# A change to a kernel

A Trainium2 kernel in Tile for eight cores. Each change is traced through the code before it is run; then its result is given, and at the end why.

## The inputs

From the reference program:

~~~python
D_MODEL = 1024
BATCH = 1
SEQ = 512
DEPTH = 1
POOL_WINDOWS = (2, 4, 8, 16)
POOL_GROUPS = len(POOL_WINDOWS)
POOL_WIDTH = D_MODEL
POOL_GROUP = POOL_WIDTH // POOL_GROUPS
SGU_CHUNK = 128
SGU_WIDTH = D_MODEL
SGU_HEADS = 8
SGU_HEAD_DIM = SGU_WIDTH // SGU_HEADS
N_BRANCHES = 2
IN_WIDTH = POOL_WIDTH + 2 * SGU_WIDTH + N_BRANCHES * D_MODEL
D_FF = 2816
CONV_WIDTH = 3
PLE_DIM = 256
EPS = 1e-6
kernel_name = "hybrid_pool_sgu_convffn_ple"
_drawn_inputs = setup_float32
def setup_float32(seed: int = 0) -> dict:
    key = jax.random.key(0)
    ks = jax.random.split(key, 24)
    f32 = jnp.float32
    L, D = DEPTH, D_MODEL
    def nrm(k, shape, scale):
        return jax.random.normal(k, shape, f32) * scale
    def gain(k, shape):
        return 1.0 + 0.05 * jax.random.normal(k, shape, f32)
    return {
        "x": nrm(ks[0], (BATCH, SEQ, D), 1.0),
        "p": nrm(ks[1], (DEPTH, BATCH, SEQ, PLE_DIM), 1.0),
        "mix_norm": gain(ks[2], (L, D)),
        "w_in": nrm(ks[3], (L, D, IN_WIDTH), D ** -0.5),
        "w_pool": nrm(ks[4], (L, POOL_GROUPS, POOL_GROUP, POOL_GROUP), POOL_GROUP ** -0.5),
        "pool_scale": gain(ks[5], (L, POOL_WIDTH)),
        "sgu_norm": gain(ks[6], (L, SGU_WIDTH)),
        "w_spatial": nrm(ks[7], (L, SGU_HEADS, SGU_CHUNK, SGU_CHUNK), 0.5 * SGU_CHUNK ** -0.5),
        "b_spatial": gain(ks[8], (L, SGU_HEADS, SGU_CHUNK)),
        "w_branch_a": nrm(ks[9], (L, POOL_WIDTH, D), POOL_WIDTH ** -0.5),
        "w_branch_b": nrm(ks[10], (L, SGU_WIDTH, D), SGU_WIDTH ** -0.5),
        "w_out": nrm(ks[11], (L, D, D), D ** -0.5),
        "ffn_norm": gain(ks[12], (L, D)),
        "w_up": nrm(ks[13], (L, D, 2 * D_FF), D ** -0.5),
        "conv_w": nrm(ks[14], (L, CONV_WIDTH, 2 * D_FF), CONV_WIDTH ** -0.5),
        "conv_b": nrm(ks[15], (L, 2 * D_FF), 0.02),
        "w_down": nrm(ks[16], (L, D_FF, D), D_FF ** -0.5),
        "ple_norm": gain(ks[17], (L, D)),
        "w_ple_gate": nrm(ks[18], (L, D, D), D ** -0.5),
        "w_ple": nrm(ks[19], (L, PLE_DIM, D), PLE_DIM ** -0.5),
        "final_norm": gain(ks[20], (D,)),
    }
def setup_float32(seed=0):
    import zlib
    import numpy as np
    out = dict(_drawn_inputs(seed))
    spreads = {}
    factors = {'sgu_norm': 22.593,
     'b_spatial': 3.796,
     'conv_b': 4.319,
     'ple_norm': 74.622,
     'pool_scale': 4.297,
     'ffn_norm': 3.277}
    for name, (base, spread) in spreads.items():
        noise = np.random.default_rng([zlib.crc32(name.encode()), seed]).standard_normal(out[name].shape)
        drawn = base * np.exp(spread * noise) if base else spread * noise
        out[name] = __import__('jax').numpy.asarray(drawn.astype(out[name].dtype))
    for name, factor in factors.items():
        out[name] = (out[name] * factor).astype(out[name].dtype)
    return out
def setup_inputs():
    return {k: jnp.asarray(v).astype(jnp.bfloat16) for k, v in setup_float32(0).items()}
~~~

## The kernel

This version passes the check below. Parts that the changes do not touch are left out, as marked.

~~~python
from contextlib import ExitStack
import numpy as np
import ml_dtypes
from concourse import mybir
import concourse.bass as bass
from concourse.libnrt import logical_to_physical_core_id, get_dma_mask_from_physical, PhysicalAddress
ALL = ("core_a", "core_b", "hbm")
def input_shard_spec():
    pair = ("core_a", "core_b")
    return {
        "x": (None, "hbm", None),
        "p": (None, None, ALL, None),
        "w_pool": (None, pair, None, None),
        "pool_scale": (None, pair),
        "sgu_norm": (None, pair),
        "w_spatial": (None, pair, None, None),
        "b_spatial": (None, pair, None),
        "w_branch_a": (None, None, "hbm"),
        "w_branch_b": (None, None, "hbm"),
        "w_out": (None, None, "hbm"),
        "w_down": (None, ALL, None),
    }
# ... lines 23 to 42 left out
def kernel(tc, ins, outs):
    nc = tc.nc
    bf = mybir.dt.bfloat16
    f32 = mybir.dt.float32
    i32 = mybir.dt.int32
    AF = mybir.ActivationFunctionType
    OP = mybir.AluOpType
    AX = mybir.AxisListType
    G = [list(range(8))]
    ds = bass.ds
    EPS = 1e-6
    tab_d = nc.inline_tensor(core_tables(), name="core_tab")
    id_d = nc.inline_tensor(np.eye(128, dtype=ml_dtypes.bfloat16), name="ident_tab")
    with tc.sbuf_pool(name="sb", bufs=1) as sb, tc.psum_pool(name="ps", bufs=8) as ps, ExitStack() as stack:
        def T(shape, dt, name, tag=None, bufs=None):
            return sb.tile(shape, dt, name=name, tag=tag or name, bufs=bufs)
        def P(shape, dt, name):
            return ps.tile(shape, dt, name=name, tag="bank")
# ... lines 61 to 68 left out
        drcv = [T([128, 8, 2, 64], bf, "drcv%d" % i) for i in range(4)]
        oall = T([64, 8, 1024], bf, "oall")
        received = [xh, xo, vall, rab, grc, *mp, *xall, s1all, *drcv, oall]
        cc = stack.enter_context(tc.collective(replica_groups=G, shared_outs=[t[:] for t in received], sems=len(received)))
        sems = list(cc.sems)
        stack.enter_context(tc.manual_schedule())
        def arms():
            for arm in tc.SwitchCoreId([mybir.EngineType.Pool], n=512):
                lg = arm.logical
                def send(out, in_, recv, to):
                    dst = logical_to_physical_core_id((lg - lg % 8 + to) % 128, arm.node_id_4, trn_type="TRN2")
                    mask = get_dma_mask_from_physical(arm.pa.phys, dst)
                    cc.remote_dma(out, in_, remote_sem=recv, pid=PhysicalAddress.from_phys(dst).pnc,
                                  routing_id=arm.pa.rid, dma_engine_mask=mask)
                    return bin(mask).count("1")
                yield lg % 8, send
        def to_partner(out, in_):
            recv = sems.pop()
            for me, send in arms():
                n = send(out, in_, recv, me ^ 1)
            return lambda: cc.wait_inc(recv, n, acquire=[out])
        def bcast(out, in_, **pattern):
            recv = sems.pop()
            inc = cc.remote_dma_broadcast_einops(out, in_, remote_sem=recv, **pattern)
            return lambda: cc.wait_inc(recv, inc, acquire=[out])
        def after(load, inst):
            tc.add_manual_dep(load.ins, inst.ins.name,
                              mybir.DependencyInfo(mybir.DependencyClass.Sync, mybir.DependencyReason.DATA),
                              reason="load order")
            return load
        xs = T([128, 2, 1024], bf, "xs")
        ident = T([128, 128], bf, "ident")
# ... lines 101 to 106 left out
        pid = nc.sync.partition_id()
# ... lines 108 to 110 left out
        wp = T([128, 8, 256], bf, "wp")
# ... lines 112 to 115 left out
        w_gate_v = ins["w_in"][0].rearrange("(k p) (s h c) -> p k s h c", p=128, s=5, h=2)
        tab = T([128, 296], bf, "tab")
        wpool = T([128, 2, 256], bf, "wpool")
        for w, off in ((wv, 2048), (wp, 0), (wu, 1024)):
            nc.sync.dma_start(out=w[:], in_=w_in_v[:, :, ds(off + tg * 256, 256)])
        nc.sync.dma_start(out=tab[:], in_=tab_d[ds(pid, 1), :, :].rearrange("a p c -> p (a c)"))
        nc.sync.dma_start(out=wpool[:], in_=ins["w_pool"][0, 0].rearrange("(i p) c -> p i c", p=128))
        ws = T([128, 2, 128], bf, "ws")
        nc.gpsimd.dma_start(out=ws[:], in_=ins["w_spatial"][0].rearrange("h t s -> t h s"))
# ... lines 125 to 129 left out
        nc.gpsimd.affine_select(out=tril[:], in_=tril[:], compare_op=OP.is_ge, fill=0.0, base=0,
                                pattern=[[1, 128]], channel_multiplier=-1)
        recv = sems.pop()
        for me, send in arms():
            g, a = me // 2, me % 2
            rows = xs[(g % 2) * 64:(g % 2) * 64 + 64, g // 2, :]
            n = send(xh[:], xs[112:128, 1, :], recv, me ^ 1)
            n += send(xo[a * 64:(a + 1) * 64, :], rows[:, (1 - a) * 512:(2 - a) * 512], recv, me ^ 1)
            n += send(xo[a * 64:(a + 1) * 64, :], rows[:, a * 512:(a + 1) * 512], recv, me)
        cc.wait_inc(recv, n, acquire=[xh[:], xo[:]])
        vrow = T([28, 128], bf, "vrow")
        for i, n in enumerate(("ffn_norm", "ple_norm", "final_norm")):
# ... lines 142 to 148 left out
        ones = T([128, 128], bf, "ones")
# ... lines 150 to 153 left out
        nc.vector.memset(epst[:], EPS)
        def warm(n, w=128):
            q = P([128, 128], f32, "warm")
            for _ in range(n):
                nc.tensor.matmul(q[:, 0:w], lhsT=ones[:], rhs=ones[:, 0:w], start=True, stop=True)
        def rsqrt_steps(out, x, tag):
            sh = list(x.shape)
            a = T(sh, f32, tag + "_a")
            b = T(sh, f32, tag + "_b")
            v = nc.vector
            yield v.tensor_scalar(a[:].bitcast(i32), x[:].bitcast(i32), 1, None, op0=OP.logical_shift_right)
            yield v.tensor_scalar(out[:].bitcast(i32), a[:].bitcast(i32), -1.0, float(0x5F3759DF), op0=OP.mult, op1=OP.add)
            for _ in range(2):
                yield v.tensor_tensor(b[:], out[:], out[:], op=OP.mult)
                yield v.scalar_tensor_tensor(b[:], b[:], -0.5, x[:], op0=OP.mult, op1=OP.mult)
                yield v.scalar_tensor_tensor(out[:], b[:], 1.5, out[:], op0=OP.add, op1=OP.mult)
        def rsqrt(out, x, tag):
            for _ in rsqrt_steps(out, x, tag):
                pass
        warm(22)
        xT = T([128, 8, 272], bf, "xT")
        junk = T([128, 1024], bf, "junk")
        junk2 = T([128, 1024], bf, "junk2")
        KD = 5
# ... lines 178 to 180 left out
        gmix = T([128, 8], f32, "gmix")
        for t in range(2):
            xp = P([128, 8, 128], bf, "xp")
            for k in range(8):
                nc.tensor.transpose(xp[:, k, :], xs[:, t, k * 128:(k + 1) * 128], ident[:])
            if t == 0:
                mps = P([128, 8], bf, "mps")
                nc.tensor.transpose(mps[:], mrow[:], ident[0:8, 0:8])
                nc.vector.tensor_copy(gmix[:], mps[:])
            nc.vector.tensor_tensor(xT[:, 0:KD, t * 128:(t + 1) * 128], xp[:, 0:KD, :],
# ... lines 191 to 194 left out
        nc.vector.tensor_scalar(ms[:], ss[:], 1.0 / 1024, EPS, op0=OP.mult, op1=OP.add)
        r = T([128, 2], f32, "r")
        rsqrt(r, ms, "r")
        identf = T([128, 128], f32, "identf")
        nc.vector.tensor_copy(identf[:], ident[:])
        def ztok(w, nm):
            q = P([128, 2, 256], f32, nm)
            for t in range(2):
                for k in range(8):
                    nc.tensor.matmul(q[:, t, :], lhsT=xT[:, k, t * 128:(t + 1) * 128], rhs=w[:, k, :],
                                     start=(k == 0), stop=(k == 7))
            return q
        vg = T([128, 2, 256], bf, "vg")
        vss = T([128, 2], f32, "vss")
        dg = T([128, 4, 128], f32, "dg")
        vq = ztok(wv, "vq")
        for t in range(2):
            nc.vector.tensor_scalar(dg[:, t, :], identf[:], r[:, t:t + 1], None, op0=OP.mult)
        for t in range(2):
            gel = nc.scalar.activation(vg[:, t, :], vq[:, t, :], AF.Gelu, scale=r[:, t:t + 1])
            nc.vector.scalar_tensor_tensor(junk2[:, 0:256], vg[:, t, :], 1.0, vg[:, t, :], op0=OP.mult, op1=OP.mult,
                                           accum_out=vss[:, t:t + 1])
        vsnd = T([128, 8, 2], f32, "vsnd")
# ... lines 218 to 227 left out
        w_bb = T([128, 8, 512], bf, "w_bb")
        def load_branch(n, w):
            v = ins[n][0].rearrange("(k p) c -> p k c", p=128)
            return [nc.sync.dma_start(out=w[:, h * 4:h * 4 + 4, :], in_=v[:, h * 4:h * 4 + 4, :]) for h in range(2)]
# ... lines 232 to 237 left out
        nc.scalar.activation(junk[0:16, :], xh[:], AF.Square, accum_out=ssh[:])
        def zc(w, nm, between=None):
            q = P([128, 2, 256], f32, nm)
            for j in range(2):
                for k in range(8):
                    nc.tensor.matmul(q[:, j, :], lhsT=w[:, k, j], rhs=xT[:, k, 0:256], start=(k == 0), stop=(k == 7))
                if j == 0 and between:
                    between()
            return q
        def scaled(q, nm):
            z = T([128, 2, 256], f32, nm + "_s", tag="zc", bufs=2)
            last = nc.vector.tensor_tensor(z[:], q[:], rb[:].unsqueeze(1).to_broadcast([128, 2, 256]), op=OP.mult)
            return z, last
        hp = P([128, 8, 16], bf, "hp")
        for k in range(8):
            nc.tensor.transpose(hp[:, k, :], xh[:, k * 128:(k + 1) * 128], ident[0:16, 0:16])
        uq = zc(wu[:].rearrange("p k (j c) -> p k j c", j=2), "uq")
        wsp = P([128, 2, 128], bf, "wsp")
        wsT = T([128, 2, 128], bf, "wsT")
        for j in range(2):
            nc.tensor.transpose(wsp[:, j, :], ws[:, j, :], ident[:])
        zq = ztok(wp, "zq")
        nc.vector.tensor_tensor(xT[:, :, 256:272], hp[:], gmix[:].unsqueeze(2).to_broadcast([128, 8, 16]), op=OP.mult)
        uz, _ = scaled(uq, "uz")
        u = T([128, 2, 256], bf, "u")
        nc.scalar.activation(u[:], uz[:], AF.Gelu)
        nc.vector.tensor_tensor(wsT[:], wsp[:], tril[:].unsqueeze(1).to_broadcast([128, 2, 128]), op=OP.mult)
        vsum = T([128, 2], f32, "vsum")
        msh = T([16, 1], f32, "msh")
        rv = T([128, 2], f32, "rv")
        rh = T([16, 1], f32, "rh")
        nc.vector.tensor_reduce(vsum[:], vall[:].rearrange("p r f -> p f r"), axis=AX.X, op=OP.add)
        nc.vector.tensor_scalar(msh[:], ssh[:], 1.0 / 1024, EPS, op0=OP.mult, op1=OP.add)
        nc.vector.tensor_scalar(vsum[:], vsum[:], 1.0 / 1024, EPS, op0=OP.mult, op1=OP.add)
        for _ in zip(rsqrt_steps(rv, vsum, "rv"), rsqrt_steps(rh, msh, "rh")):
            pass
        vn = T([128, 2, 256], bf, "vn")
        for t in range(2):
            nc.vector.tensor_scalar(vn[:, t, :], vg[:, t, :], rv[:, t:t + 1], None, op0=OP.mult)
        sab = T([128, 8, 4, 64], bf, "sab")
        sabv = sab[:].rearrange("p (g h) x i -> p h x g i", h=2)
        mx = P([128, 2, 256], f32, "mx")
        for j in range(2):
# ... lines 281 to 285 left out
        vcol = T([128, 28], f32, "vcol")
        nc.scalar.activation(vcol[:], vps[:], AF.Copy)
        gffn, gple, gfin = (vcol[:, i * 8:i * 8 + 8] for i in range(3))
        zhq = P([16, 256], f32, "zhq")
        for k in range(8):
            nc.tensor.matmul(zhq[:], lhsT=xT[:, k, 256:272], rhs=wp[:, k, :], start=(k == 0), stop=(k == 7))
        zpool = T([128, 2, 256], bf, "zpool")
        zh = T([16, 256], bf, "zh")
        for t in range(2):
            nc.vector.tensor_scalar(zpool[:, t, :], zq[:, t, :], r[:, t:t + 1], None, op0=OP.mult)
        mxs = T([128, 2, 256], f32, "mxs")
        for j in range(2):
            nc.vector.scalar_tensor_tensor(
                mxs[:, j, :].rearrange("p (n t) -> p n t", n=2), mx[:, j, :].rearrange("p (n t) -> p n t", n=2),
                vcol[:, 26 + j:27 + j], bsp[:, j, :].unsqueeze(1).to_broadcast([128, 2, 128]), op0=OP.mult, op1=OP.add)
        nc.vector.tensor_scalar(zh[:], zhq[:], rh[:, 0:1], None, op0=OP.mult)
        nc.vector.tensor_tensor(sabv[:, 0, 2:4], mxs[:].rearrange("p j (g i) -> p j g i", i=64),
                                u[:].rearrange("p j (g i) -> p j g i", i=64), op=OP.mult)
        pT = P([128, 2, 256], f32, "pT")
# ... lines 305 to 313 left out
        goutv = gout[:].rearrange("p (g h) k i -> p k h g i", h=2)
        aq = P([128, 2, 256], f32, "aq")
        def pool_mm():
            for j in range(2):
                for i in range(2):
                    nc.tensor.matmul(aq[:, j, :], lhsT=wpool[:, i, j * 128:(j + 1) * 128], rhs=pTs[:, i, :],
                                     start=(i == 0), stop=(i == 1))
        gaq = zc(wga, "gaq", pool_mm)
        aev = [nc.scalar.activation(sabv[:, 0, j], aq[:, j, :].rearrange("p (g i) -> p g i", i=64), AF.Copy,
                                    scale=vcol[:, 24 + j:25 + j]) for j in range(2)]
        nc.vector.tensor_copy(sabv[:, 1], sabv[:, 0])
        after(load_branch("w_branch_b", w_bb)[0], aev[0])
        bcast(rab[:], sab[:], rearrange="R p S x i -> S p R x i")()
        gaz, _ = scaled(gaq, "gaz")
        nc.scalar.activation(goutv[:, 0], gaz[:].rearrange("p h (g i) -> p h g i", i=64), AF.Tanh, scale=0.5)
        gbq = zc(wgb, "gbq")
        gbz, gb_done = scaled(gbq, "gbz")
        nc.scalar.activation(goutv[:, 1], gbz[:].rearrange("p h (g i) -> p h g i", i=64), AF.Tanh, scale=0.5)
        bcast(grc[:], gout[:], rearrange="R p S k i -> S p R k i")()
        w_o = T([128, 8, 512], bf, "w_o")
        for i, h in enumerate((th, 1 - th)):
# ... lines 335 to 343 left out
        rabv = rab[:].rearrange("p (q a) x i -> p q x a i", a=2)
        def branch(w, br, nm):
            q = P([128, 4, 128], f32, nm)
            for kh in range(2):
                for n in range(4):
                    for k in range(kh * 4, kh * 4 + 4):
                        nc.tensor.matmul(q[:, n, :], lhsT=w[:, k, n * 128:(n + 1) * 128],
                                         rhs=rabv[:, k // 2, br * 2 + k % 2], start=(kh == n == k == 0), stop=(n == 3 and k == 7))
            return q
        gk = grc[:].rearrange("p (q a) k i -> p q k a i", a=2)
        def v4(x):
            return x.rearrange("p q (a i) -> p q a i", a=2)
        ya = branch(w_ba, 0, "ya")
        yb = branch(w_bb, 1, "yb")
        ma = T([128, 4, 128], f32, "ma")
        nc.vector.scalar_tensor_tensor(v4(ma[:]), gk[:, :, 0], 1.0, v4(ya[:]), op0=OP.add, op1=OP.mult)
# ... lines 360 to 363 left out
            nc.vector.scalar_tensor_tensor(v4(mb[:, s, :]), gk[:, s, 1], 1.0, v4(yb[:, s, :]), op0=OP.add, op1=OP.mult)
            mo_done = nc.vector.tensor_tensor(mo[i][:], ma[:, s, :], mb[:, s, :], op=OP.add)
            to_partner(mp[i][:], mo[i][:])()
        w_up = T([128, 2, 2, 2, 2, 352], bf, "w_up")
        upv = ins["w_up"][0].rearrange("(h i j p) (s c) -> p i h j s c", p=128, h=2, i=2, s=2)
        def load_up(i, h, gate=None):
            for j in range(2):
                ld = nc.sync.dma_start(out=w_up[:, i, h, j], in_=upv[:, i, h, j, :, ds(pid * 352, 352)])
                if j == 0 and gate is not None:
                    after(ld, gate)
        load_up(0, 0, mo_done)
        load_up(0, 1)
        oq = [P([128, 2, 128], f32, "oq%d" % i) for i in range(2)]
        x1 = [T([128, 2, 128], bf, "x1_%d" % i) for i in range(2)]
        sq1 = T([128, 4, 128], bf, "sq1")
        def out_mm(i, ks):
            for k in ks:
                src = (mo if k < 4 else mp)[(k % 4) // 2]
                for n in range(2):
                    c = (i * 2 + n) * 128
                    nc.tensor.matmul(oq[i][:, n, :], lhsT=w_o[:, k, c:c + 128], rhs=src[:, k % 2, :],
                                     start=(k == n == 0), stop=(n == 1 and k == 7))
        for i in range(2):
            out_mm(i, range(4))
        for i in range(2):
            out_mm(i, range(4, 8))
            x1i = nc.vector.scalar_tensor_tensor(x1[i][:], oq[i][:], 0.5, xoT[:, 2 * i:2 * i + 2, :], op0=OP.mult, op1=OP.add)
            nc.scalar.activation(sq1[:, 2 * i:2 * i + 2, :], x1[i][:], AF.Square)
            bcast(xall[i][:], x1[i][:].rearrange("p j t -> p (j t)"), repeat="R p f -> S p R f")()
            load_up(1, i, x1i)
        st1 = P([128, 1], f32, "st1")
        for k in range(4):
            nc.tensor.matmul(st1[:], lhsT=sq1[:, k, :], rhs=ones[:, 0:1], start=(k == 0), stop=(k == 3))
        s1 = T([128, 1], f32, "s1")
        nc.vector.tensor_copy(s1[:], st1[:])
        bcast(s1all[:], s1[:], repeat="R p f -> S p R f")()
        crow = T([8, 352], bf, "crow")
        nc.sync.dma_start(out=crow[0:6, :], in_=ins["conv_w"][0].rearrange("k (h c) -> (k h) c", h=2)[:, ds(pid * 352, 352)])
        nc.sync.dma_start(out=crow[6:8, :], in_=ins["conv_b"][0].rearrange("(h c) -> h c", h=2)[:, ds(pid * 352, 352)])
        pm = T([64, 256], bf, "pm")
        nc.sync.dma_start(out=pm[:], in_=ins["p"][0, 0])
        w_dn = T([128, 3, 1024], bf, "w_dn")
        nc.sync.dma_start(out=w_dn[:, 0:2, :], in_=ins["w_down"][0, 0:256, :].rearrange("(k p) c -> p k c", p=128))
        nc.sync.dma_start(out=w_dn[0:96, 2, :], in_=ins["w_down"][0, 256:352, :])
        xres = T([128, 8, 64], bf, "xres")
# ... lines 409 to 415 left out
        w_g = T([128, 8, 1024], bf, "w_g")
        gv = ins["w_ple_gate"][0].rearrange("(k p) c -> p k c", p=128)
        for h in range(2):
            nc.sync.dma_start(out=w_g[:, :, h * 512:(h + 1) * 512], in_=gv[:, :, h * 512:(h + 1) * 512])
        for h in range(2):
            for j in range(2):
                k = h * 4 + j
                nc.vector.tensor_scalar(w_up[:, 0, h, j], w_up[:, 0, h, j], gffn[:, k:k + 1], None, op0=OP.mult)
        def up_mm(q, j, s, i):
            n = 128 if j < 2 else 96
            for h in range(2):
                for jj in range(2):
                    nc.tensor.matmul(q[0:n].rearrange("p (a g i) -> p a g i", a=2, g=4),
                                     lhsT=w_up[:, i, h, jj, s, j * 128:j * 128 + n],
                                     rhs=xall[i][:].rearrange("p (g h) (j a i) -> p h j a g i", h=2, j=2, a=2)[:, h, jj],
                                     start=(i == h == jj == 0), stop=(i == h == jj == 1))
        uq = {(j, s): P([128, 512], f32, "uq%d%d" % (j, s)) for j in range(2) for s in range(2)}
        warm(20)
        for j in range(2):
            for s in range(2):
                up_mm(uq[j, s], j, s, 0)
        ms1 = T([128, 4], f32, "ms1")
        sv = s1all[:].rearrange("p (g h) f -> p g (h f)", h=2)
        nc.vector.tensor_tensor(ms1[:], sv[:, :, 0], sv[:, :, 1], op=OP.add)
        nc.vector.tensor_scalar(ms1[:], ms1[:], 1.0 / 1024, EPS, op0=OP.mult, op1=OP.add)
        r1 = T([128, 4], f32, "r1")
        rsqrt(r1, ms1, "r1")
        for g in range(4):
            nc.vector.tensor_scalar(dg[:, g, :], identf[:], r1[:, g:g + 1], None, op0=OP.mult)
        r1q = P([128, 2, 4, 64], f32, "r1q")
        for g in range(4):
            nc.tensor.matmul(r1q[:, :, g, :], lhsT=onesf[:], rhs=dg[:, g, :], start=True, stop=True)
        r1b = T([128, 512], f32, "r1b")
        nc.scalar.activation(r1b[:], r1q[:].rearrange("p a g i -> p (a g i)"), AF.Copy)
        for h in range(2):
            for j in range(2):
                k = h * 4 + 2 + j
                if j == 0:
                    nc.scalar.activation(w_up[:, 1, h, j], w_up[:, 1, h, j], AF.Copy, scale=gffn[:, k:k + 1])
                else:
                    nc.vector.tensor_scalar(w_up[:, 1, h, j], w_up[:, 1, h, j], gffn[:, k:k + 1], None, op0=OP.mult)
        cps = P([128, 3, 8], bf, "cps")
        for j in range(3):
            n = 128 if j < 2 else 96
            nc.tensor.transpose(cps[0:n, j, :], crow[:, j * 128:j * 128 + n], ident[0:8, 0:8])
        cv = T([128, 3, 8], f32, "cv")
        nc.scalar.activation(cv[:, 0:2, :], cps[:, 0:2, :], AF.Copy)
        nc.scalar.activation(cv[0:96, 2, :], cps[0:96, 2, :], AF.Copy)
        fT = T([128, 3, 512], bf, "fT")
        tiles = [(j, s) for j in range(3) for s in range(2)]
        ups, cs, gs = {}, {}, {}
        def rows(i):
            return 128 if tiles[i][0] < 2 else 96
        def scale_up(i, q):
            n = rows(i)
            ups[i] = sb.tile([128, 512], f32, name="up", bufs=3)
            nc.vector.tensor_tensor(ups[i][0:n], q[0:n], r1b[0:n], op=OP.mult)
        def tap2(i):
            n, (j, s) = rows(i), tiles[i]
            cs[i] = sb.tile([128, 512], f32, name="c", bufs=3)
            nc.scalar.activation(cs[i][0:n], ups[i][0:n], AF.Identity, scale=cv[0:n, j, 4 + s:5 + s], bias=cv[0:n, j, 6 + s:7 + s])
        def taps(i):
            n, (j, s) = rows(i), tiles[i]
            for tap, d in ((2, 1), (0, 2)):
                nc.vector.scalar_tensor_tensor(cs[i][0:n, d:], ups[i][0:n, 0:512 - d], cv[0:n, j, tap + s:tap + s + 1],
                                               cs[i][0:n, d:], op0=OP.mult, op1=OP.add)
        upb = T([128, 2, 514], bf, "upb")
        nc.vector.memset(upb[:, :, 0:2], 0.0)
        dgc = T([96, 2, 3, 96], bf, "dgc")
        for s in range(2):
            for tap in range(3):
                nc.scalar.activation(dgc[:, s, tap, :], ident[0:96, 0:96], AF.Copy,
                                     scale=cv[0:96, 2, 2 * tap + s:2 * tap + s + 1])
        def diag_taps(s):
            q = P([128, 512], f32, "cq%d" % s)
            for tap in range(3):
                nc.tensor.matmul(q[0:96], lhsT=dgc[:, s, tap, :], rhs=upb[0:96, s, tap:tap + 512],
                                 start=(tap == 0), stop=(tap == 2))
            return q
        def gelu(i):
            gs[i] = sb.tile([128, 512], f32, name="g", bufs=2)
            nc.scalar.activation(gs[i][0:rows(i)], cs[i][0:rows(i)], AF.Gelu)
        def product(i, eng):
            n, j = rows(i), tiles[i][0]
            eng.tensor_tensor(fT[0:n, j, :], gs[i - 1][0:n], cs[i][0:n], op=OP.mult)
        for i in range(4):
            up_mm(uq[tiles[i]], *tiles[i], 1)
        for i in (4, 5):
            uq[tiles[i]] = P([128, 512], f32, "uq%d" % i)
# ... lines 505 to 520 left out
        gs[4] = sb.tile([128, 512], f32, name="g", bufs=2)
# ... lines 522 to 533 left out
        pl, gz, gt, x3 = (tail[:, i] for i in range(4))
        nc.scalar.activation(pl[:], plq[:], AF.Copy, scale=0.5)
        def bc(g, i=0, n=8):
            return g[:, i:i + n].unsqueeze(2).to_broadcast([128, n, 64])
        HV = (slice(0, 4), slice(4, 8))
        dsnds = T([128, 4, 8, 2, 64], bf, "dsnd", tag="w_ba")
        sq2 = T([128, 8, 64], bf, "sq2")
        h3 = T([128, 8, 64], bf, "h3")
        dq = {}
        def down(c, js):
            for j in js:
                n = 128 if j < 2 else 96
                nc.tensor.matmul(dq[c][:], lhsT=w_dn[0:n, j, c * 128:(c + 1) * 128], rhs=fT[0:n, j, :],
                                 start=(j == 0), stop=(j == 2))
        ND = 5
# ... lines 549 to 562 left out
            else:
                nc.scalar.activation(dsnds[:, c // 2, :, c % 2, :], src, AF.Copy)
        nc.scalar.preload_act_table(AF.Sqrt)
        x2 = [P([128, 4, 64], f32, "x2_%d" % i) for i in range(2)]
        gq = [P([128, 4, 64], f32, "gq%d" % i) for i in range(2)]
        st2 = P([128, 64], f32, "st2")
        warm(12)
        for i in range(4):
            c = slice(2 * i, 2 * i + 2)
            xi = x2[i // 2][:, (i % 2) * 2:(i % 2) * 2 + 2, :]
            nc.tensor.matmul(xi, lhsT=ident[:], rhs=xres[:, c, :], start=True, stop=False)
            for rr in range(8):
                nc.tensor.matmul(xi, lhsT=ident[:], rhs=drcv[i][:, rr], start=False, stop=(rr == 7))
            nc.vector.tensor_tensor(h3[:, c, :], xi, bc(gple, 2 * i, 2), op=OP.mult)
            nc.scalar.activation(sq2[:, c, :], xi, AF.Square)
            if i % 2:
                if i == 3:
                    for k in range(8):
                        nc.tensor.matmul(st2[:], lhsT=ones[:], rhs=sq2[:, k, :], start=(k == 0), stop=(k == 7))
                for n in range(8):
                    for k in range(2 * i - 2, 2 * i + 2):
                        nc.tensor.matmul(gq[n // 4][:, n % 4, :], lhsT=w_g[:, k, n * 128:(n + 1) * 128], rhs=h3[:, k, :],
                                         start=(n % 4 == k == 0), stop=(n % 4 == 3 and k == 7))
        sd2 = T([128, 64], f32, "sd2")
        nc.scalar.activation(sd2[:], st2[:], AF.Sqrt, scale=1.0 / 1024, bias=epst[:])
        nc.scalar.preload_act_table(AF.Tanh)
# ... lines 589 to 595 left out
        nc.scalar.preload_act_table(AF.Sqrt)
        for i in range(2):
            nc.vector.scalar_tensor_tensor(x3[:, HV[i], :], gt[:, HV[i], :], 1.0, pl[:, HV[i], :], op0=OP.add, op1=OP.mult)
            nc.vector.tensor_tensor(x3[:, HV[i], :], x3[:, HV[i], :], x2[i][:], op=OP.add)
            nc.scalar.activation(sq3[:, HV[i], :], x3[:, HV[i], :], AF.Square)
            nc.gpsimd.tensor_tensor(x3g[:, HV[i], :], x3[:, HV[i], :], bc(gfin, 4 * i, 4), op=OP.mult)
        st3 = P([64, 1], f32, "st3")
# ... lines 603 to 608 left out
        os_ = T([64, 1024], bf, "os_")
# ... lines 610 to 614 left out
            ops.append(q[:].rearrange("p k c -> p (k c)"))
        nc.vector.tensor_scalar(os_[:, 0:512], ops[0], rs3[:, 0:1], None, op0=OP.mult)
        nc.scalar.activation(os_[:, 512:1024], ops[1], AF.Copy, scale=rs3[:, 0:1])
        bcast(oall[:], os_[:], repeat="R p f -> S p R f")()
        nc.sync.dma_start(out=outs[0][0].rearrange("(r p) c -> p r c", p=64), in_=oall[:])
~~~

## The check

Each version is built for the chip and then run in the instruction-level simulator with its race detector on. The run must end, and the outputs must be finite and agree with the reference within bounds. A version can fail by a data race, a semaphore race, a deadlock, NaN or inf, wrong values, a read of memory that it has not written, or a refusal by the build. The simulator fills memory that was never written with NaN and refuses most reads of bytes that still belong to an earlier tile. Tile gives a tile its slot at its first write; tiles of one tag take their slots in the order in which the code first writes them, while other ready work may be reordered; a deadlock over slots is found when the kernel is built.

## Change 1, to the kernel above

~~~diff
--- before.py
+++ after.py
@@ -75,16 +75,19 @@
         def arms():
             for arm in tc.SwitchCoreId([mybir.EngineType.Pool], n=512):
                 lg = arm.logical
+                def phys(rank):
+                    return logical_to_physical_core_id((lg - lg % 8 + rank) % 128, arm.node_id_4, trn_type="TRN2")
                 def send(out, in_, recv, to):
-                    dst = logical_to_physical_core_id((lg - lg % 8 + to) % 128, arm.node_id_4, trn_type="TRN2")
+                    dst = phys(to)
                     mask = get_dma_mask_from_physical(arm.pa.phys, dst)
                     cc.remote_dma(out, in_, remote_sem=recv, pid=PhysicalAddress.from_phys(dst).pnc,
                                   routing_id=arm.pa.rid, dma_engine_mask=mask)
                     return bin(mask).count("1")
-                yield lg % 8, send
+                total = sum(bin(get_dma_mask_from_physical(phys(q), phys(0))).count("1") for q in range(8))
+                yield lg % 8, send, total
         def to_partner(out, in_):
             recv = sems.pop()
-            for me, send in arms():
+            for me, send, _ in arms():
                 n = send(out, in_, recv, me ^ 1)
             return lambda: cc.wait_inc(recv, n, acquire=[out])
         def bcast(out, in_, **pattern):
@@ -116,9 +119,13 @@
         w_gate_v = ins["w_in"][0].rearrange("(k p) (s h c) -> p k s h c", p=128, s=5, h=2)
         tab = T([128, 296], bf, "tab")
         wpool = T([128, 2, 256], bf, "wpool")
+        crow = T([8, 352], bf, "crow")
         for w, off in ((wv, 2048), (wp, 0), (wu, 1024)):
             nc.sync.dma_start(out=w[:], in_=w_in_v[:, :, ds(off + tg * 256, 256)])
-        nc.sync.dma_start(out=tab[:], in_=tab_d[ds(pid, 1), :, :].rearrange("a p c -> p (a c)"))
+            if off == 2048:
+                nc.sync.dma_start(out=tab[:], in_=tab_d[ds(pid, 1), :, :].rearrange("a p c -> p (a c)"))
+        nc.sync.dma_start(out=crow[0:6, :], in_=ins["conv_w"][0].rearrange("k (h c) -> (k h) c", h=2)[:, ds(pid * 352, 352)])
+        nc.sync.dma_start(out=crow[6:8, :], in_=ins["conv_b"][0].rearrange("(h c) -> h c", h=2)[:, ds(pid * 352, 352)])
         nc.sync.dma_start(out=wpool[:], in_=ins["w_pool"][0, 0].rearrange("(i p) c -> p i c", p=128))
         ws = T([128, 2, 128], bf, "ws")
         nc.gpsimd.dma_start(out=ws[:], in_=ins["w_spatial"][0].rearrange("h t s -> t h s"))
@@ -130,7 +137,7 @@
         nc.gpsimd.affine_select(out=tril[:], in_=tril[:], compare_op=OP.is_ge, fill=0.0, base=0,
                                 pattern=[[1, 128]], channel_multiplier=-1)
         recv = sems.pop()
-        for me, send in arms():
+        for me, send, _ in arms():
             g, a = me // 2, me % 2
             rows = xs[(g % 2) * 64:(g % 2) * 64 + 64, g // 2, :]
             n = send(xh[:], xs[112:128, 1, :], recv, me ^ 1)
@@ -184,6 +191,8 @@
             for k in range(8):
                 nc.tensor.transpose(xp[:, k, :], xs[:, t, k * 128:(k + 1) * 128], ident[:])
             if t == 0:
+                identf = T([128, 128], f32, "identf")
+                nc.vector.tensor_copy(identf[:], ident[:])
                 mps = P([128, 8], bf, "mps")
                 nc.tensor.transpose(mps[:], mrow[:], ident[0:8, 0:8])
                 nc.vector.tensor_copy(gmix[:], mps[:])
@@ -195,13 +204,11 @@
         nc.vector.tensor_scalar(ms[:], ss[:], 1.0 / 1024, EPS, op0=OP.mult, op1=OP.add)
         r = T([128, 2], f32, "r")
         rsqrt(r, ms, "r")
-        identf = T([128, 128], f32, "identf")
-        nc.vector.tensor_copy(identf[:], ident[:])
         def ztok(w, nm):
-            q = P([128, 2, 256], f32, nm)
+            q = [P([128, 256], f32, nm + str(t)) for t in range(2)]
             for t in range(2):
                 for k in range(8):
-                    nc.tensor.matmul(q[:, t, :], lhsT=xT[:, k, t * 128:(t + 1) * 128], rhs=w[:, k, :],
+                    nc.tensor.matmul(q[t][:], lhsT=xT[:, k, t * 128:(t + 1) * 128], rhs=w[:, k, :],
                                      start=(k == 0), stop=(k == 7))
             return q
         vg = T([128, 2, 256], bf, "vg")
@@ -211,7 +218,7 @@
         for t in range(2):
             nc.vector.tensor_scalar(dg[:, t, :], identf[:], r[:, t:t + 1], None, op0=OP.mult)
         for t in range(2):
-            gel = nc.scalar.activation(vg[:, t, :], vq[:, t, :], AF.Gelu, scale=r[:, t:t + 1])
+            gel = nc.scalar.activation(vg[:, t, :], vq[t][:], AF.Gelu, scale=r[:, t:t + 1])
             nc.vector.scalar_tensor_tensor(junk2[:, 0:256], vg[:, t, :], 1.0, vg[:, t, :], op0=OP.mult, op1=OP.mult,
                                            accum_out=vss[:, t:t + 1])
         vsnd = T([128, 8, 2], f32, "vsnd")
@@ -251,16 +258,18 @@
         hp = P([128, 8, 16], bf, "hp")
         for k in range(8):
             nc.tensor.transpose(hp[:, k, :], xh[:, k * 128:(k + 1) * 128], ident[0:16, 0:16])
+        zq = ztok(wp, "zq")
         uq = zc(wu[:].rearrange("p k (j c) -> p k j c", j=2), "uq")
+        zhq = P([16, 256], f32, "zhq")
+        for k in range(8):
+            nc.tensor.matmul(zhq[:], lhsT=xT[:, k, 256:272], rhs=wp[:, k, :], start=(k == 0), stop=(k == 7))
         wsp = P([128, 2, 128], bf, "wsp")
         wsT = T([128, 2, 128], bf, "wsT")
         for j in range(2):
             nc.tensor.transpose(wsp[:, j, :], ws[:, j, :], ident[:])
-        zq = ztok(wp, "zq")
         nc.vector.tensor_tensor(xT[:, :, 256:272], hp[:], gmix[:].unsqueeze(2).to_broadcast([128, 8, 16]), op=OP.mult)
-        uz, _ = scaled(uq, "uz")
+        zpool = T([128, 2, 256], bf, "zpool")
         u = T([128, 2, 256], bf, "u")
-        nc.scalar.activation(u[:], uz[:], AF.Gelu)
         nc.vector.tensor_tensor(wsT[:], wsp[:], tril[:].unsqueeze(1).to_broadcast([128, 2, 128]), op=OP.mult)
         vsum = T([128, 2], f32, "vsum")
         msh = T([16, 1], f32, "msh")
@@ -269,11 +278,14 @@
         nc.vector.tensor_reduce(vsum[:], vall[:].rearrange("p r f -> p f r"), axis=AX.X, op=OP.add)
         nc.vector.tensor_scalar(msh[:], ssh[:], 1.0 / 1024, EPS, op0=OP.mult, op1=OP.add)
         nc.vector.tensor_scalar(vsum[:], vsum[:], 1.0 / 1024, EPS, op0=OP.mult, op1=OP.add)
-        for _ in zip(rsqrt_steps(rv, vsum, "rv"), rsqrt_steps(rh, msh, "rh")):
-            pass
+        for i, _ in enumerate(zip(rsqrt_steps(rv, vsum, "rv"), rsqrt_steps(rh, msh, "rh"))):
+            if i in (1, 4):
+                nc.vector.tensor_scalar(zpool[:, i // 4, :], zq[i // 4][:], r[:, i // 4:i // 4 + 1], None, op0=OP.mult)
         vn = T([128, 2, 256], bf, "vn")
         for t in range(2):
             nc.vector.tensor_scalar(vn[:, t, :], vg[:, t, :], rv[:, t:t + 1], None, op0=OP.mult)
+        uz, _ = scaled(uq, "uz")
+        nc.scalar.activation(u[:], uz[:], AF.Gelu)
         sab = T([128, 8, 4, 64], bf, "sab")
         sabv = sab[:].rearrange("p (g h) x i -> p h x g i", h=2)
         mx = P([128, 2, 256], f32, "mx")
@@ -286,19 +298,13 @@
         vcol = T([128, 28], f32, "vcol")
         nc.scalar.activation(vcol[:], vps[:], AF.Copy)
         gffn, gple, gfin = (vcol[:, i * 8:i * 8 + 8] for i in range(3))
-        zhq = P([16, 256], f32, "zhq")
-        for k in range(8):
-            nc.tensor.matmul(zhq[:], lhsT=xT[:, k, 256:272], rhs=wp[:, k, :], start=(k == 0), stop=(k == 7))
-        zpool = T([128, 2, 256], bf, "zpool")
         zh = T([16, 256], bf, "zh")
-        for t in range(2):
-            nc.vector.tensor_scalar(zpool[:, t, :], zq[:, t, :], r[:, t:t + 1], None, op0=OP.mult)
+        nc.vector.tensor_scalar(zh[:], zhq[:], rh[:, 0:1], None, op0=OP.mult)
         mxs = T([128, 2, 256], f32, "mxs")
         for j in range(2):
             nc.vector.scalar_tensor_tensor(
                 mxs[:, j, :].rearrange("p (n t) -> p n t", n=2), mx[:, j, :].rearrange("p (n t) -> p n t", n=2),
                 vcol[:, 26 + j:27 + j], bsp[:, j, :].unsqueeze(1).to_broadcast([128, 2, 128]), op0=OP.mult, op1=OP.add)
-        nc.vector.tensor_scalar(zh[:], zhq[:], rh[:, 0:1], None, op0=OP.mult)
         nc.vector.tensor_tensor(sabv[:, 0, 2:4], mxs[:].rearrange("p j (g i) -> p j g i", i=64),
                                 u[:].rearrange("p j (g i) -> p j g i", i=64), op=OP.mult)
         pT = P([128, 2, 256], f32, "pT")
@@ -322,13 +328,13 @@
         aev = [nc.scalar.activation(sabv[:, 0, j], aq[:, j, :].rearrange("p (g i) -> p g i", i=64), AF.Copy,
                                     scale=vcol[:, 24 + j:25 + j]) for j in range(2)]
         nc.vector.tensor_copy(sabv[:, 1], sabv[:, 0])
-        after(load_branch("w_branch_b", w_bb)[0], aev[0])
+        after(load_branch("w_branch_b", w_bb)[0], aev[1])
         bcast(rab[:], sab[:], rearrange="R p S x i -> S p R x i")()
         gaz, _ = scaled(gaq, "gaz")
         nc.scalar.activation(goutv[:, 0], gaz[:].rearrange("p h (g i) -> p h g i", i=64), AF.Tanh, scale=0.5)
         gbq = zc(wgb, "gbq")
-        gbz, gb_done = scaled(gbq, "gbz")
-        nc.scalar.activation(goutv[:, 1], gbz[:].rearrange("p h (g i) -> p h g i", i=64), AF.Tanh, scale=0.5)
+        gbz, _ = scaled(gbq, "gbz")
+        gb_done = nc.scalar.activation(goutv[:, 1], gbz[:].rearrange("p h (g i) -> p h g i", i=64), AF.Tanh, scale=0.5)
         bcast(grc[:], gout[:], rearrange="R p S k i -> S p R k i")()
         w_o = T([128, 8, 512], bf, "w_o")
         for i, h in enumerate((th, 1 - th)):
@@ -350,9 +356,36 @@
                         nc.tensor.matmul(q[:, n, :], lhsT=w[:, k, n * 128:(n + 1) * 128],
                                          rhs=rabv[:, k // 2, br * 2 + k % 2], start=(kh == n == k == 0), stop=(n == 3 and k == 7))
             return q
+        cps = P([128, 3, 8], bf, "cps")
+        for j in range(3):
+            n = 128 if j < 2 else 96
+            nc.tensor.transpose(cps[0:n, j, :], crow[:, j * 128:j * 128 + n], ident[0:8, 0:8])
+        cv = T([128, 3, 8], f32, "cv")
+        nc.scalar.activation(cv[:, 0:2, :], cps[:, 0:2, :], AF.Copy)
+        nc.scalar.activation(cv[0:96, 2, :], cps[0:96, 2, :], AF.Copy)
+        dgc = T([96, 2, 3, 96], bf, "dgc")
+        for s in range(2):
+            for tap in range(3):
+                nc.scalar.activation(dgc[:, s, tap, :], ident[0:96, 0:96], AF.Copy,
+                                     scale=cv[0:96, 2, 2 * tap + s:2 * tap + s + 1])
         gk = grc[:].rearrange("p (q a) k i -> p q k a i", a=2)
         def v4(x):
             return x.rearrange("p q (a i) -> p q a i", a=2)
+        w_up = T([128, 2, 2, 2, 2, 352], bf, "w_up")
+        upv = ins["w_up"][0].rearrange("(h i j p) (s c) -> p i h j s c", p=128, h=2, i=2, s=2)
+        def load_up(i, h, gate=None):
+            for j in range(2):
+                ld = nc.sync.dma_start(out=w_up[:, i, h, j], in_=upv[:, i, h, j, :, ds(pid * 352, 352)])
+                if j == 0 and gate is not None:
+                    after(ld, gate)
+        def fold_norm(i, h, j, eng):
+            k = h * 4 + i * 2 + j
+            if eng is nc.scalar:
+                eng.activation(w_up[:, i, h, j], w_up[:, i, h, j], AF.Copy, scale=gffn[:, k:k + 1])
+            else:
+                eng.tensor_scalar(w_up[:, i, h, j], w_up[:, i, h, j], gffn[:, k:k + 1], None, op0=OP.mult)
+        load_up(0, 0)
+        load_up(0, 1)
         ya = branch(w_ba, 0, "ya")
         yb = branch(w_bb, 1, "yb")
         ma = T([128, 4, 128], f32, "ma")
@@ -364,15 +397,7 @@
             nc.vector.scalar_tensor_tensor(v4(mb[:, s, :]), gk[:, s, 1], 1.0, v4(yb[:, s, :]), op0=OP.add, op1=OP.mult)
             mo_done = nc.vector.tensor_tensor(mo[i][:], ma[:, s, :], mb[:, s, :], op=OP.add)
             to_partner(mp[i][:], mo[i][:])()
-        w_up = T([128, 2, 2, 2, 2, 352], bf, "w_up")
-        upv = ins["w_up"][0].rearrange("(h i j p) (s c) -> p i h j s c", p=128, h=2, i=2, s=2)
-        def load_up(i, h, gate=None):
-            for j in range(2):
-                ld = nc.sync.dma_start(out=w_up[:, i, h, j], in_=upv[:, i, h, j, :, ds(pid * 352, 352)])
-                if j == 0 and gate is not None:
-                    after(ld, gate)
-        load_up(0, 0, mo_done)
-        load_up(0, 1)
+        load_up(1, 0, mo_done)
         oq = [P([128, 2, 128], f32, "oq%d" % i) for i in range(2)]
         x1 = [T([128, 2, 128], bf, "x1_%d" % i) for i in range(2)]
         sq1 = T([128, 4, 128], bf, "sq1")
@@ -385,21 +410,22 @@
                                      start=(k == n == 0), stop=(n == 1 and k == 7))
         for i in range(2):
             out_mm(i, range(4))
+        for h in range(2):
+            for j in range(2):
+                fold_norm(0, h, j, nc.scalar)
         for i in range(2):
             out_mm(i, range(4, 8))
             x1i = nc.vector.scalar_tensor_tensor(x1[i][:], oq[i][:], 0.5, xoT[:, 2 * i:2 * i + 2, :], op0=OP.mult, op1=OP.add)
             nc.scalar.activation(sq1[:, 2 * i:2 * i + 2, :], x1[i][:], AF.Square)
             bcast(xall[i][:], x1[i][:].rearrange("p j t -> p (j t)"), repeat="R p f -> S p R f")()
-            load_up(1, i, x1i)
+            if i:
+                load_up(1, 1, x1i)
         st1 = P([128, 1], f32, "st1")
         for k in range(4):
             nc.tensor.matmul(st1[:], lhsT=sq1[:, k, :], rhs=ones[:, 0:1], start=(k == 0), stop=(k == 3))
         s1 = T([128, 1], f32, "s1")
-        nc.vector.tensor_copy(s1[:], st1[:])
+        nc.vector.tensor_scalar(s1[:], st1[:], 1.0 / 1024, EPS / 2, op0=OP.mult, op1=OP.add)
         bcast(s1all[:], s1[:], repeat="R p f -> S p R f")()
-        crow = T([8, 352], bf, "crow")
-        nc.sync.dma_start(out=crow[0:6, :], in_=ins["conv_w"][0].rearrange("k (h c) -> (k h) c", h=2)[:, ds(pid * 352, 352)])
-        nc.sync.dma_start(out=crow[6:8, :], in_=ins["conv_b"][0].rearrange("(h c) -> h c", h=2)[:, ds(pid * 352, 352)])
         pm = T([64, 256], bf, "pm")
         nc.sync.dma_start(out=pm[:], in_=ins["p"][0, 0])
         w_dn = T([128, 3, 1024], bf, "w_dn")
@@ -418,9 +444,8 @@
         for h in range(2):
             nc.sync.dma_start(out=w_g[:, :, h * 512:(h + 1) * 512], in_=gv[:, :, h * 512:(h + 1) * 512])
         for h in range(2):
-            for j in range(2):
-                k = h * 4 + j
-                nc.vector.tensor_scalar(w_up[:, 0, h, j], w_up[:, 0, h, j], gffn[:, k:k + 1], None, op0=OP.mult)
+            fold_norm(1, h, 0, nc.scalar)
+            fold_norm(1, h, 1, nc.vector)
         def up_mm(q, j, s, i):
             n = 128 if j < 2 else 96
             for h in range(2):
@@ -431,36 +456,24 @@
                                      start=(i == h == jj == 0), stop=(i == h == jj == 1))
         uq = {(j, s): P([128, 512], f32, "uq%d%d" % (j, s)) for j in range(2) for s in range(2)}
         warm(20)
-        for j in range(2):
-            for s in range(2):
-                up_mm(uq[j, s], j, s, 0)
+        for s in range(2):
+            up_mm(uq[0, s], 0, s, 0)
+        for s in range(2):
+            up_mm(uq[0, s], 0, s, 1)
+        for s in range(2):
+            up_mm(uq[1, s], 1, s, 0)
         ms1 = T([128, 4], f32, "ms1")
         sv = s1all[:].rearrange("p (g h) f -> p g (h f)", h=2)
         nc.vector.tensor_tensor(ms1[:], sv[:, :, 0], sv[:, :, 1], op=OP.add)
-        nc.vector.tensor_scalar(ms1[:], ms1[:], 1.0 / 1024, EPS, op0=OP.mult, op1=OP.add)
         r1 = T([128, 4], f32, "r1")
         rsqrt(r1, ms1, "r1")
-        for g in range(4):
-            nc.vector.tensor_scalar(dg[:, g, :], identf[:], r1[:, g:g + 1], None, op0=OP.mult)
+        nc.vector.tensor_tensor(dg[:], identf[:].unsqueeze(1).to_broadcast([128, 4, 128]),
+                                r1[:].unsqueeze(2).to_broadcast([128, 4, 128]), op=OP.mult)
         r1q = P([128, 2, 4, 64], f32, "r1q")
         for g in range(4):
             nc.tensor.matmul(r1q[:, :, g, :], lhsT=onesf[:], rhs=dg[:, g, :], start=True, stop=True)
         r1b = T([128, 512], f32, "r1b")
         nc.scalar.activation(r1b[:], r1q[:].rearrange("p a g i -> p (a g i)"), AF.Copy)
-        for h in range(2):
-            for j in range(2):
-                k = h * 4 + 2 + j
-                if j == 0:
-                    nc.scalar.activation(w_up[:, 1, h, j], w_up[:, 1, h, j], AF.Copy, scale=gffn[:, k:k + 1])
-                else:
-                    nc.vector.tensor_scalar(w_up[:, 1, h, j], w_up[:, 1, h, j], gffn[:, k:k + 1], None, op0=OP.mult)
-        cps = P([128, 3, 8], bf, "cps")
-        for j in range(3):
-            n = 128 if j < 2 else 96
-            nc.tensor.transpose(cps[0:n, j, :], crow[:, j * 128:j * 128 + n], ident[0:8, 0:8])
-        cv = T([128, 3, 8], f32, "cv")
-        nc.scalar.activation(cv[:, 0:2, :], cps[:, 0:2, :], AF.Copy)
-        nc.scalar.activation(cv[0:96, 2, :], cps[0:96, 2, :], AF.Copy)
         fT = T([128, 3, 512], bf, "fT")
         tiles = [(j, s) for j in range(3) for s in range(2)]
         ups, cs, gs = {}, {}, {}
@@ -481,11 +494,6 @@
                                                cs[i][0:n, d:], op0=OP.mult, op1=OP.add)
         upb = T([128, 2, 514], bf, "upb")
         nc.vector.memset(upb[:, :, 0:2], 0.0)
-        dgc = T([96, 2, 3, 96], bf, "dgc")
-        for s in range(2):
-            for tap in range(3):
-                nc.scalar.activation(dgc[:, s, tap, :], ident[0:96, 0:96], AF.Copy,
-                                     scale=cv[0:96, 2, 2 * tap + s:2 * tap + s + 1])
         def diag_taps(s):
             q = P([128, 512], f32, "cq%d" % s)
             for tap in range(3):
@@ -498,7 +506,7 @@
         def product(i, eng):
             n, j = rows(i), tiles[i][0]
             eng.tensor_tensor(fT[0:n, j, :], gs[i - 1][0:n], cs[i][0:n], op=OP.mult)
-        for i in range(4):
+        for i in (2, 3):
             up_mm(uq[tiles[i]], *tiles[i], 1)
         for i in (4, 5):
             uq[tiles[i]] = P([128, 512], f32, "uq%d" % i)
@@ -563,26 +571,27 @@
             else:
                 nc.scalar.activation(dsnds[:, c // 2, :, c % 2, :], src, AF.Copy)
         nc.scalar.preload_act_table(AF.Sqrt)
-        x2 = [P([128, 4, 64], f32, "x2_%d" % i) for i in range(2)]
+        x2 = [P([128, 2, 64], f32, "x2_%d" % i) for i in range(4)]
         gq = [P([128, 4, 64], f32, "gq%d" % i) for i in range(2)]
         st2 = P([128, 64], f32, "st2")
-        warm(12)
+        def gate_mm(ks):
+            for n in range(8):
+                for k in ks:
+                    nc.tensor.matmul(gq[n // 4][:, n % 4, :], lhsT=w_g[:, k, n * 128:(n + 1) * 128], rhs=h3[:, k, :],
+                                     start=(n % 4 == k == 0), stop=(n % 4 == 3 and k == 7))
         for i in range(4):
             c = slice(2 * i, 2 * i + 2)
-            xi = x2[i // 2][:, (i % 2) * 2:(i % 2) * 2 + 2, :]
-            nc.tensor.matmul(xi, lhsT=ident[:], rhs=xres[:, c, :], start=True, stop=False)
+            nc.tensor.matmul(x2[i][:], lhsT=ident[:], rhs=xres[:, c, :], start=True, stop=False)
             for rr in range(8):
-                nc.tensor.matmul(xi, lhsT=ident[:], rhs=drcv[i][:, rr], start=False, stop=(rr == 7))
-            nc.vector.tensor_tensor(h3[:, c, :], xi, bc(gple, 2 * i, 2), op=OP.mult)
-            nc.scalar.activation(sq2[:, c, :], xi, AF.Square)
-            if i % 2:
-                if i == 3:
-                    for k in range(8):
-                        nc.tensor.matmul(st2[:], lhsT=ones[:], rhs=sq2[:, k, :], start=(k == 0), stop=(k == 7))
-                for n in range(8):
-                    for k in range(2 * i - 2, 2 * i + 2):
-                        nc.tensor.matmul(gq[n // 4][:, n % 4, :], lhsT=w_g[:, k, n * 128:(n + 1) * 128], rhs=h3[:, k, :],
-                                         start=(n % 4 == k == 0), stop=(n % 4 == 3 and k == 7))
+                nc.tensor.matmul(x2[i][:], lhsT=ident[:], rhs=drcv[i][:, rr], start=False, stop=(rr == 7))
+            nc.vector.tensor_tensor(h3[:, c, :], x2[i][:], bc(gple, 2 * i, 2), op=OP.mult)
+            nc.scalar.activation(sq2[:, c, :], x2[i][:], AF.Square)
+            if i == 2:
+                gate_mm(range(2))
+        gate_mm(range(2, 6))
+        gate_mm((6, 7))
+        for k in range(8):
+            nc.tensor.matmul(st2[:], lhsT=ones[:], rhs=sq2[:, k, :], start=(k == 0), stop=(k == 7))
         sd2 = T([128, 64], f32, "sd2")
         nc.scalar.activation(sd2[:], st2[:], AF.Sqrt, scale=1.0 / 1024, bias=epst[:])
         nc.scalar.preload_act_table(AF.Tanh)
@@ -596,7 +605,9 @@
         nc.scalar.preload_act_table(AF.Sqrt)
         for i in range(2):
             nc.vector.scalar_tensor_tensor(x3[:, HV[i], :], gt[:, HV[i], :], 1.0, pl[:, HV[i], :], op0=OP.add, op1=OP.mult)
-            nc.vector.tensor_tensor(x3[:, HV[i], :], x3[:, HV[i], :], x2[i][:], op=OP.add)
+            for c in (2 * i, 2 * i + 1):
+                cs_ = slice(2 * c, 2 * c + 2)
+                nc.vector.tensor_tensor(x3[:, cs_, :], x3[:, cs_, :], x2[c][:], op=OP.add)
             nc.scalar.activation(sq3[:, HV[i], :], x3[:, HV[i], :], AF.Square)
             nc.gpsimd.tensor_tensor(x3g[:, HV[i], :], x3[:, HV[i], :], bc(gfin, 4 * i, 4), op=OP.mult)
         st3 = P([64, 1], f32, "st3")
@@ -615,5 +626,9 @@
             ops.append(q[:].rearrange("p k c -> p (k c)"))
         nc.vector.tensor_scalar(os_[:, 0:512], ops[0], rs3[:, 0:1], None, op0=OP.mult)
         nc.scalar.activation(os_[:, 512:1024], ops[1], AF.Copy, scale=rs3[:, 0:1])
-        bcast(oall[:], os_[:], repeat="R p f -> S p R f")()
+        recv = sems.pop()
+        for me, send, total in arms():
+            send(oall[:, me, :], os_[:], recv, 0)
+            if me == 0:
+                cc.wait_inc(recv, total, acquire=[oall[:]])
         nc.sync.dma_start(out=outs[0][0].rearrange("(r p) c -> p r c", p=64), in_=oall[:])
~~~

### Trace

1. The diff in order.
   - `arms()` yields a third value, `total`, and adds `phys`. `to_partner` and the halo send unpack three values.
   - `crow` and its two loads move up. The `tab` load moves after `wv`.
   - `identf` moves into the `t == 0` branch.
   - `ztok` returns two banks instead of one, and the readers of `vq` index `vq[t]`.
   - `zq` moves before `uq`. The `zhq` matmuls move up behind `uq`. `zpool` scaling goes into the rsqrt loop. `uz`/`u` move after `vn`, and `zh` moves.
   - The gates use `aev[1]` and the Tanh.
   - `cps`, `cv`, `dgc`, `w_up` and `load_up` move before the `branch` calls, and `fold_norm` is new there. `fold_norm(0, ...)` goes to ScalarE.
   - `s1` carries the mean and `EPS / 2`. The `up_mm` order changes, and `dg` is formed in one op.
   - `x2` becomes four banks. `gate_mm` replaces the nested loop, `warm(12)` goes, and `st2` moves last. The x3 add is split.
   - The last broadcast becomes sends to core 0 with a wait in one arm.

2. Do the semaphores still count? `sems` has one entry per tile in `received`. The old `bcast(oall...)` popped one, and the new `recv = sems.pop()` pops one, so the count agrees. Core q's sender mask is `get_dma_mask_from_physical(arm.pa.phys, dst)`, and `total` sums the same function over `phys(q), phys(0)` for q = 0..7. Core 0 also sends to itself, as the halo code does with `send(..., recv, me)`. The expected sum therefore matches the eight sends.

3. `crow`, `identf` and the `tab` move. `crow[0:6]` and `crow[6:8]` are loaded before the `cps` transposes, which read `crow[:, j*128:j*128+n]` over all 8 rows; columns 0 to 351 are covered. `identf` is copied from `ident`, which the transposes just above already read. Both close.

4. `ztok` with two banks. For t = 0, `q[0]` takes k = 0..7 with `start=(k == 0)`; for t = 1, `q[1]` does the same. Each group now has its own bank. `vq[t][:]` and `zq[i // 4][:]` are `[128, 256]` and match `vg[:, t, :]` and `zpool[:, t, :]`. The zip yields eight steps, so i = 1 and i = 4 both occur and fill `zpool` 0 and 1. Both use `r`, computed earlier. Closed.

5. The moved `zhq`. The old text had, in order, the `hp` transposes, then `nc.vector.tensor_tensor(xT[:, :, 256:272], hp[:], ...)`, and much later the `zhq` matmuls with `lhsT=xT[:, k, 256:272]`. The new text has `hp`, `zq`, `uq`, then `nc.tensor.matmul(zhq[:], lhsT=xT[:, k, 256:272], rhs=wp[:, k, :], ...)` for k = 0..7, then the `wsp` transposes, and only then the write to `xT[:, :, 256:272]`. Who writes columns 256 to 271 before the matmul at k = 0?
   - `xT` is `T([128, 8, 272], ...)`, its own tag with one slot.
   - The printed early writer is `xT[:, 0:KD, t * 128:(t + 1) * 128]`. For t = 0 it covers columns 0 to 127, for t = 1 columns 128 to 255.
   - Lines 191 to 194 are left out. They follow that write inside or just after the t loop.
   - The halo needs `hp`, which is only transposed from `xh` here, and its only printed evacuation is the later line.

   So no printed line has put bytes in columns 256 to 271.

6. Could the dependency tracker reorder the two? Dependencies follow the order in which instructions are written. A matmul that reads before a write is met becomes a write-after-read edge: the VectorE write waits for the matmul. Moreover TensorE starts and completes its matmuls in program order, as the Trainium skill states on the tensor engine page, and nothing here makes it wait for the VectorE op. Hence at k = 0 the matmul loads 16 columns of `xT` that have never been written, and the same holds at k = 4 and k = 7. The simulator's fill there is NaN. The consequence runs on through `zh` from `zhq[:]`, then the pooling and `sab`. This holds on every core and every schedule.

7. PSUM slots around that hunk. `hp`, `zq0`, `zq1`, `uq`, `zhq`, `wsp` make six banks, and `mx` a seventh. `hp` is released by the xT write, which waits only on `zhq`, already issued. No printed cycle appears; the left-out lines 281 to 285 hold the rest.

8. `fold_norm` and `w_up`. k = h*4 + i*2 + j gives 0, 1, 4, 5 for i = 0 and 2, 3, 6, 7 for i = 1, equal to the old indices. Each half is folded once: i = 0 in the loop before the x1 loop, i = 1 after `w_g`. `gffn` comes from `vcol`, earlier. `load_up(0,0)`, `(0,1)`, `(1,0)`, `(1,1)` each occur once. Closed.

9. `s1` and `ms1`. Each core's sum is scaled by 1/1024 with `EPS / 2`; `ms1` adds two, so the mean and one EPS result, as before.

10. `up_mm` order. `uq[0, s]` gets i = 0 then i = 1; `uq[1, s]` gets i = 0 here and i = 1 in `for i in (2, 3)`, since `tiles[2]` and `tiles[3]` are (1,0) and (1,1). Start at i = 0, h = jj = 0 and stop at the last still hold, and each group owns its bank. The `dg` product takes two SBUF inputs, both `[128, 4, 128]` by broadcast, starting in the same quadrant.

11. `gate_mm`. The first call with ks 0, 1 issues n = 0, k = 0 with start, which clears the bank bits; n = 1..3 find them clear and overwrite, as the Trainium skill's PSUM page describes. ks 2..5 and 6, 7 accumulate, with stop at n = 3 and 7, k = 7. `h3` for chunks 0 and 1 is written at i = 0, before the call at i = 2. `x2` (4), `gq` (2) and `st2` make seven banks, within eight. Closed.

12. The last send. Only core 0 gets `oall`; on cores 1 to 7 the final DMA `in_=oall[:]` has no printed writer, and the wait sits under `if me == 0`. Whether those cores' outputs count is not printed. It could be a second read of the same kind, but comes far later than step 5.

13. Weighing. The certain and earliest fault is step 5: the `zhq` matmuls read `xT[:, k, 256:272]` before the only printed line that writes it. The NaN that follows is its consequence; the read of unwritten memory comes first. The forecast is a failure by reading memory that was never written, with NaN the next most likely label.

Verdict before the run: it reads memory that it has not written, or goes out of bounds (chance of passing: 3 in 100).

### Result

The version read memory that it had not written, or went out of bounds.

~~~text
concourse.bass_interp.WorkerFailure: Worker process crashed during simulation: 1 (exit code 1), 2 (exit code 1), 3 (exit code 1), 4 (exit code 1), 7 (exit code 1), 8 (exit code 1)
Worker 1 raised RuntimeError: Attempt to read data for sbuf tensor xT_1727 (id: 41) accessed memory that's uninitialized
(The other workers' errors are in this exception's `raised`, and on stderr.)
~~~

## Trying a fix

Step 5 already found this fault: the moved zhq matmuls read xT[:, k, 256:272] before the VectorE product of hp and gmix writes those columns. The message's sbuf tensor xT_1727, reported uninitialized by Worker 1, is that tile; the name ties it to no other printed read.

~~~diff
--- before.py
+++ after.py
@@ -259,4 +259,5 @@
         for k in range(8):
             nc.tensor.transpose(hp[:, k, :], xh[:, k * 128:(k + 1) * 128], ident[0:16, 0:16])
+        nc.vector.tensor_tensor(xT[:, :, 256:272], hp[:], gmix[:].unsqueeze(2).to_broadcast([128, 8, 16]), op=OP.mult)
         zq = ztok(wp, "zq")
         uq = zc(wu[:].rearrange("p k (j c) -> p k j c", j=2), "uq")
@@ -268,5 +269,4 @@
         for j in range(2):
             nc.tensor.transpose(wsp[:, j, :], ws[:, j, :], ident[:])
-        nc.vector.tensor_tensor(xT[:, :, 256:272], hp[:], gmix[:].unsqueeze(2).to_broadcast([128, 8, 16]), op=OP.mult)
         zpool = T([128, 2, 256], bf, "zpool")
         u = T([128, 2, 256], bf, "u")
~~~

The halo columns are now written directly after the hp transposes, so the zhq matmuls get a read-after-write wait. The write needs only hp and gmix, both earlier, so it adds no cycle, and no tile is added. The main risk is step 12: on cores 1 to 7 the last DMA reads oall, to which nobody sends there. If the simulator refuses that read, the first fault hid a second one. Chance of passing: 55 in 100.

The patched version read memory that it had not written, or went out of bounds.

~~~text
concourse.bass_interp.WorkerFailure: Worker process crashed during simulation: 2 (exit code 1), 3 (exit code 1), 4 (exit code 1), 6 (exit code 1), 7 (exit code 1), 8 (exit code 1)
Worker 2 raised RuntimeError: Attempt to read data for sbuf tensor oall_114 (id: 20) accessed memory that's uninitialized
(The other workers' errors are in this exception's `raised`, and on stderr.)
~~~

### A second try, on top of the first

The first cause held: xT_1727 is gone from the message, and a fault that it hid now shows, the one step 12 raised. Worker 2 reports oall_114 as uninitialized. The change replaced the last broadcast by send(oall[:, me, :], os_[:], recv, 0), so all eight cores send their block to core 0 only. The wait stands under if me == 0, but the DMA into outs[0][0] with in_=oall[:] still runs on every core. On cores 1 to 7 nothing printed writes oall; a wait there could only order the read, not supply bytes. A repair has to bring all eight blocks to every core that stores. Limiting the store to core 0 would leave the other cores' outputs unwritten, and a memset would store filler in them. The broadcast pushes each os_ to every oall, so its lines are restored.

~~~diff
--- before.py
+++ after.py
@@ -627,8 +627,4 @@
         nc.vector.tensor_scalar(os_[:, 0:512], ops[0], rs3[:, 0:1], None, op0=OP.mult)
         nc.scalar.activation(os_[:, 512:1024], ops[1], AF.Copy, scale=rs3[:, 0:1])
-        recv = sems.pop()
-        for me, send, total in arms():
-            send(oall[:, me, :], os_[:], recv, 0)
-            if me == 0:
-                cc.wait_inc(recv, total, acquire=[oall[:]])
+        bcast(oall[:], os_[:], repeat="R p f -> S p R f")()
         nc.sync.dma_start(out=outs[0][0].rearrange("(r p) c -> p r c", p=64), in_=oall[:])
~~~

Every core now receives all eight blocks in oall before its last DMA, in the form of the version that passes. bcast pops the one entry of sems that the arms popped, so that count stays; total is merely unused. The run got as far as the last read, which makes an earlier crash unlikely. What remains is a wrong value or a race reported only at the end, from the moved scalings, the four x2 banks or gate_mm, which the trace found sound. Chance of passing: 88 in 100.

The patched version passed the check.

Both faults are cured: the halo columns are written before `zhq` reads them, and every storing core receives `oall`. The patched version was not run on a chip. The second patch gives up collection on core 0 alone. In the first cause, "ties it to no other printed read" is false: `ztok` and `zc` also read `xT`, at columns 0 to 255. The change's other hunks were run only together.

## Why change 1 failed

The deciding rule for `xT` is that dependencies follow the order in which instructions are traced: a write traced after a read gives a write-after-read edge, so it cannot supply that read. Before the change the same write stood well above the `zhq` matmuls, which therefore depended on it. The first try moved that write past `zq`, `uq`, `zhq` and `wsp` only; of these only `zhq` reads `xT` beyond column 255, so the advance of the run with the first patch to the read of `oall` shows it as the reader.

The second rule is that a wait for a count orders a later read but supplies no bytes: each core reads its own `oall`, and only a sender that addresses it fills it. Before the change the broadcast pushed every block to all eight cores, which protected the final DMA.

On a chip the matmuls would multiply whatever bytes lay in SBUF, with `zh` taking the result, and cores 1 to 7 would store whatever lay in their `oall`.

The trace in hindsight. Step 5 decided the first failure, with step 6 giving the edge's direction; lines 191 to 194, left out, stayed unread. One step is false. Step 7: the `xT` write "waits only on `zhq`"; it also reads `hp` and `gmix`, so it waits for the `hp` transposes and the `gmix` copy as well. Step 6's NaN running on through `zh` was not run, because the simulator refused the read first.

Step 12's doubt was borne out once the first fault was gone: it was a second read of the same kind. Whether the outputs of cores 1 to 7 count stays open, since the patched version stores full data on every core. Step 7's account of slots rested partly on left-out lines; the patched version built.

To carry over. When matmuls are hoisted, check for each column range of their operands which line writes it and whether that line still stands above them; a write left below is ordered after the read. When a broadcast is narrowed to one receiver, check every read of the buffer on the other cores.
